# Modulated transformer block with convolution, gated linear attention and routed experts

A Trainium2 kernel in raw Bass, and a series of changes to it. Each change is traced through the code, then its result is given.

The kernel normalizes and modulates 384 tokens, runs a convolution branch and a gated linear attention branch, adds the residual, and then applies a shared expert and the top 8 of 64 routed experts per token. All SBUF buffers are views at fixed offsets of one `arena` tensor, so several views share bytes at different times, and eight PSUM banks are handed on by counters in `bank_full` and `bank_free`. Experts are ordered by token count and packed into 36 quads of 128 columns; for each quad `mark` builds `onehot`, `table` turns it into row numbers and weights, token rows are gathered from `h2_dram`, and results are scattered to `rows_dram`. Tokens that do not fit their expert's width go through spill loops. Each engine runs its own instruction stream, ordered against the others by named semaphores and, for Pool, ACT and DVE, on itself by `link`, which increments a chain semaphore and waits for it.

## The inputs

The reference program's inputs, by name, type and shape:

~~~text
x_prompt: float32 [1, 128, 1024]
x_sample: float32 [1, 256, 1024]
state_gla: float32 [1, 1, 2, 4, 128, 128]
c: float32 [1, 1024]
c_ctx: float32 [1024]
w_mod: float32 [1, 1024, 6144]
b_mod: float32 [1, 6144]
norm1_w: float32 [1, 1024]
w_in: float32 [1, 1024, 5664]
conv_w: float32 [1, 3, 512]
conv_b: float32 [1, 512]
w_decay: float32 [1, 2, 16, 512]
b_decay: float32 [1, 2, 512]
gla_norm_w: float32 [1, 4, 128]
w_br_conv: float32 [1, 512, 1024]
w_br_gla: float32 [1, 512, 1024]
w_out: float32 [1, 1024, 1024]
norm2_w: float32 [1, 1024]
w_router: float32 [1, 1024, 64]
b_router: float32 [1, 64]
w_gate_e: float32 [1, 64, 1024, 256]
w_up_e: float32 [1, 64, 1024, 256]
w_down_e: float32 [1, 64, 256, 1024]
w_gate_s: float32 [1, 1024, 256]
w_up_s: float32 [1, 1024, 256]
w_down_s: float32 [1, 256, 1024]
final_norm_w: float32 [1024]
~~~

## The kernel

This version passes the check below. Parts that the changes do not touch are left out, as marked.

~~~python
from contextlib import ExitStack
import concourse.bass as bass
from concourse import mybir
F32 = mybir.dt.float32
BF16 = mybir.dt.bfloat16
I32 = mybir.dt.int32
U8 = mybir.dt.uint8
ALU = mybir.AluOpType
ACT = mybir.ActivationFunctionType
AX = mybir.AxisListType
P = 128
D = 1024
KT = D // P
CTX = 128
LAT = 256
TOK = CTX + LAT
NT = TOK // P
SEQ_OF = [0, 1, 1]
ROWS = 128
GRID = 64
DC = 512
CT = DC // P
NH = 4
CHUNK = 64
NCH = TOK // CHUNK
RANK = 16
GATE_NORM = 16.0
NE = 64
TOPK = 8
DE = 256
ROUTED_SCALE = 2.5
EPS = 1e-6
CLAMP = 80.0 * GATE_NORM
C_U, C_GB, C_GC, C_Q, C_K, C_V, C_GO, C_LR = (512 * i for i in range(8))
C_GBC = C_LR + 2 * RANK
C_GBG = C_GBC + D
UNITS = 5
UNIT = 2048
NXS = 6
FAR = 8192.0
BIG, MIDDLE = 8, 24
def plan_quads():
    big = [[(r, 0, 128)] for r in range(BIG)]
    pairs = [[(BIG + i, 0, 96), (NE - 1 - i, 96, 32)] for i in range(MIDDLE - BIG)]
    half = (NE - MIDDLE - len(pairs)) // 2
    pairs += [[(MIDDLE + i, 0, 64), (NE - 1 - len(pairs) - i, 64, 64)] for i in range(half)]
    n = len(big) + len(pairs)
    return [big.pop(0) if -(-i * BIG // n) < -(-(i + 1) * BIG // n) else pairs.pop(0) for i in range(n)]
QUADS = plan_quads()
NQ = len(QUADS)
NARROW = NE - (MIDDLE - BIG)
SCAN = {0: [0, 1, 2, 3, 4, 5], 1: [1, 0, 5, 4, 3, 2]}
LAST = {0: CHUNK - 1, 1: 0}
MID = {0: CHUNK // 2 - 1, 1: CHUNK // 2}
def mods_after(unit):
    places = [("u", 0), ("u", 1), ("gc", 0), ("gc", 1), ("gc", 1), ("gb", 0), ("gb", 1), ("gb", 1),
              ("k", 0), ("k", 1), ("k", 1), ("q", 0), ("q", 1), ("q", 1), ("v", 1), ("v", 1)]
    return [("mod", 1 + n // KT, n % KT) for n, place in enumerate(places) if place == unit]
# ... lines 59 to 69 left out
ROW_JOBS = [(name, s, i, r + 32 * i, part) for pair in ((("bg1", 0, 1), ("bb", 64, 1)), (("ba", 0, 2), ("bg2", 64, 2)))
# ... lines 71 to 102 left out
def program(nc, x_prompt, x_sample, state_gla, c, c_ctx, w_mod, b_mod, norm1_w, w_in, conv_w, conv_b,
# ... lines 104 to 117 left out
    h2_dram = nc.dram_tensor("h2_rows", [TOK, D], F32).ap()
    rows_dram = nc.dram_tensor("expert_rows", [TOK * TOPK, D], F32).ap()
    with ExitStack() as ctx:
        def sem(name):
            return ctx.enter_context(nc.semaphore(name))
        SIZE = 53200
        arena = ctx.enter_context(nc.sbuf_tensor("arena", [P, SIZE], F32))
        banks = [ctx.enter_context(nc.psum_tensor(f"bank{i}", [P, 512], F32)) for i in range(8)]
        top = [0]
        def take(n):
            a = top[0]
            top[0] += n
            assert top[0] <= SIZE, (top[0], SIZE)
            return a
        def at(a, *shape):
            n = 1
            for s in shape:
                n *= s
            v = arena[:, a:a + n]
            if len(shape) == 2:
                return v.rearrange("p (a b) -> p a b", b=shape[1])
            if len(shape) == 3:
                return v.rearrange("p (a b c) -> p a b c", b=shape[1], c=shape[2])
            if len(shape) == 4:
                return v.rearrange("p (a b c d) -> p a b c d", b=shape[1], c=shape[2], d=shape[3])
            return v
# ... lines 144 to 172 left out
        masked = at(a_st, 2, 2, TOK)
        take(4 * 3 * UNIT - top[0])
        expert_w = at(0, NXS, 3 * UNIT)
        a_decay = take(3072)
# ... lines 177 to 190 left out
        last_w = at(a_hT, D)
        assert top[0] == NXS * 3 * UNIT
        a_cum = take(3072)
        cond_cols = at(a_cum, KT, 32)
        cum = at(a_cum, 2, NH, TOK)
        x1 = at(a_cum, NT, D)
        a_h2 = take(3072)
        qry_f = at(a_h2, 2, NH, TOK)
        norm2_rows = at(a_h2, 512)
        h2 = at(a_h2, NT, D)
        y_shared = h2
        a_x = take(4096)
        xn = at(a_x, NT, D)
        states = at(a_x, 2 * NH, 4, P)
        g2_rows = at(take(2048), 2, D)
        def score_tile(n):
            return at(a_x + 3 * NE * n, NT, NE)
        scores, biased, rest, chosen, rank = (score_tile(n) for n in range(5))
        top8 = at(a_x + 3 * NE * 5, NT, 8)
        weight_sum = at(a_x + 3 * NE * 5 + 24, NT)
# ... lines 211 to 217 left out
        actT_h = at(a_x + 2048 + 768, NT, DE)
        x_g = [at(a, D) for a in (a_x, a_x + D)]
        y_e = [at(a, D) for a in (a_x + 2 * D, a_x + 3 * D)]
        a_rows = take(1536)
        mod_rows = at(a_rows, 3, 512)
        vals = at(a_rows, NT, NE, 4)
        onehot = at(a_rows + 768, 2, NT, ROWS)
        a_z = take(512)
        wr = at(a_z, KT, NE)
        restart = at(take(TOK), TOK)
        mask = [arena[:, a:a + TOK // 4].bitcast(U8) for a in (take(TOK // 4), take(TOK // 4))]
        sel = at(take(2 * P), 2, P)
        rows_in = at(take(P), P)
        eye32 = at(take(32), 32)
        modT = at(take(96), 4, 4, 2)
        cols = at(take(44), 44)
        scale1 = at(take(16), KT, 2)
        scond = at(take(16), 2, KT)
        total = at(take(24), 24)
        a_last = at(take(48), 2, 24)
        router_b = at(take(NE), NE)
        x_T = at(a_z, KT, P)
        act_e = at(a_z + 1024, DE)
        actT_e = at(a_z + 1280, DE)
        qv = at(a_z + 1536, 2, 2, NT, 4)
        order_i = at(a_z + 1584, NE).bitcast(I32)
        wt = at(a_z + 1648, 4)
        rows_i = at(a_z + 1652, 4, 2).bitcast(I32)
        count_row = at(a_z + 1664, NE)
        room = at(a_z + 1728, NE)
        assert a_z + 1792 <= top[0]
        iota_i = at(take(P), P).bitcast(I32)
        iota1 = iota_i.bitcast(F32)
        part_i = at(take(1), 1).bitcast(I32)
        part_f = at(take(1), 1)
        far = at(take(2), 2)
        most_f = at(take(1), 1)
        most_i = at(take(1), 1).bitcast(I32)
        tok_far = at(take(2 * NT), 2, NT)
        a_before = take(64)
        before = arena[:, a_before:top[0]].bitcast(BF16)
        ones_b = arena[:, take(64):top[0]].bitcast(BF16)
        downward = at(a_before, P)
        chosen_b = arena[:, take(96):top[0]].bitcast(BF16).rearrange("p (t e) -> p t e", t=NT)
        ident = at(take(P), P)
        ones = at(take(P), P)
        stat = at(take(16), 16)
        stat2 = at(take(16), 16)
        sem_names = ("cond_in cond_zeroed lr_spread shared_in chosen_ready perm_ready order_ready vals_ready tokens_ready moe_done norm_w_in rows_in routed_ready final_sq final_sqrt final_ready mean_ready low_summed ssil_ready state_done out_done zeroed scale_ready norm2_in small_in x_in state_in wd_in lr_in mod_b_in router_in x_again_in "
                     "act_chain dve_chain pool_chain mod_unit_used "
                     "consts cond_ready sumsq xn_ready mod_ready rstd_ready "
                     "abs_ready log_ready cum_ready last_ready exp_ready fac_ready conv_done "
                     "sq_ready ro_ready sqrt_ready gla_ready merged_ready x1_ready "
                     "x1_sq x1_sqrt h2_ready h2_out").split()
        S = {n: sem(n) for n in sem_names}
# ... lines 273 to 275 left out
        def bank(job):
            return banks[bank_of[job]]
        def full(eng, job):
            eng.wait_ge(bank_full[bank_of[job]], turn_of[job] + 1)
        def last_in(b):
            return [j for j in jobs if bank_of[j] == b][-1]
        def drained(eng, job):
            eng.wait_ge(bank_free[bank_of[job]], turn_of[job] + 1)
        def free(ins, job):
            ins.then_inc(bank_free[bank_of[job]], 1)
# ... lines 286 to 298 left out
        def unit_source(u):
            if u[0] == "mod":
                return w_mod0[:, u[1] * 2048:(u[1] + 1) * 2048].rearrange("(p k) n -> k p n", k=KT)[u[2]]
            if u[0] in ("wbc", "wbg"):
                w = (w_br_conv if u[0] == "wbc" else w_br_gla)[0]
                return w[:, u[1] * 512:(u[1] + 1) * 512].rearrange("(k p) n -> p k n", p=P)
            if u[0] == "wo":
# ... lines 306 to 308 left out
        def unit_view(u):
            n = unit_at[u]
            v = ring[:, n % UNITS, :]
            if u[0] == "mod":
                return v
            if u[0] in ("wbc", "wbg"):
                return v.rearrange("p (k n) -> p k n", k=4)
            return v.rearrange("p (k n) -> p k n", k=KT)
        rows_all = arena[:, 0:NT * TOPK * D].rearrange("p (t k d) -> p t k d", t=NT, k=TOPK)
        low_rows_in = [sem(f"low_rows_in{t}") for t in range(NT)]
        high_rows_in = [sem(f"high_rows_in{t}") for t in range(NT)]
        ex_names = ("picked onehot_done tab_done rows_ready rows_seen xtr_done xT_a xT_b gu_done sil_done act_done "
                    "actp_done actT_done y_done y_a y_b").split()
        X = []
# ... lines 323 to 327 left out
        spill_ready = sem("spill_ready")
        experts = [(i, rank) for i, quad in enumerate(QUADS) for rank, off, width in quad]
        slot_of = {rank: j % NXS for j, (i, rank) in enumerate(experts)}
        turn_at = {rank: j // NXS + 1 for j, (i, rank) in enumerate(experts)}
        def tiles(quad):
            if len(quad) == 1:
                return [(0, 128, quad[0][0])]
            step = 64 if quad[0][2] == 64 else 32
            return [(off + d, step, rank) for rank, off, width in quad for d in range(0, width, step)]
        def load_expert(eng, x, e, u):
            for n, w in enumerate((w_gate_e, w_up_e)):
                eng.dma_start(expert_w[:, u, UNIT * n:UNIT * n + UNIT],
                              w[0, bass.ds(e, 1)].rearrange("a (p k) f -> p (a k f)", p=P)).then_inc(x["w_gu"][u], 16)
            eng.dma_start(expert_w[:, u, 2 * UNIT:3 * UNIT],
                          w_down_e[0, bass.ds(e, 1)].rearrange("a (p k) n -> p (a k n)", p=P)).then_inc(x["w_dn"][u], 16)
        def spill(eng, body):
            eng.wait_ge(S["tokens_ready"], 1)
            most = eng.value_load(most_i[0:1, 0:1], min_val=0, max_val=TOK)
            for c in range(TOK // ROWS):
                with eng.If(most > ROWS * c):
                    body(eng, X[1], c)
        def pick(pool, b, s, e):
            return pool.tensor_copy(qv[:, b, s], vals[:, :, bass.ds(e, 1), :].rearrange("p t e v -> p t (e v)"))
        def mark(dve, b, s, off, width, falling=False):
            numbers = downward[:, P - width:P] if falling else iota1[:, 0:width]
            return dve.tensor_tensor(onehot[:, b, :, off:off + width],
                                     numbers.unsqueeze(1).to_broadcast([P, NT, width]),
                                     qv[:, b, s, :, 0:1].to_broadcast([P, NT, width]), ALU.is_equal)
        def table(pe, b, s, off, width):
            for t in range(NT):
                ins = pe.matmul(banks[7][off:off + width, 0:4], onehot[:, b, t, off:off + width], qv[:, b, s, t, :],
                                start=(t == 0), stop=(t == NT - 1))
            return ins
        def row_numbers(dve, b):
            dve.tensor_tensor(rows_i[:, b, :], banks[7][:, 1:3], far, ALU.add)
            return dve.tensor_copy(wt[:, b:b + 1], banks[7][:, 3:4])
        bound = {}
        def gather_rows(pool, x, g, b):
            pool.sem_inc(x["rows_seen"], 1)
            pool.indirect_dma_start(out=x_g[b], out_offset=None, in_=h2_dram,
                                    in_offset=bass.IndirectOffsetOnAxis(ap=rows_i[:, g, 0:1], axis=0),
                                    bounds_check=bound["gather"], oob_is_err=False).then_inc(x["gathered"][b], 16)
        def scatter_rows(pool, x, g, b):
            pool.sem_inc(x["rows_seen"], 1)
            pool.indirect_dma_start(out=rows_dram,
                                    out_offset=bass.IndirectOffsetOnAxis(ap=rows_i[:, g, 1:2], axis=0),
                                    in_=y_e[b], in_offset=None,
                                    bounds_check=bound["scatter"], oob_is_err=False).then_inc(x["scattered"][b], 16)
        def rows_to_features(pe, b):
            for k in range(KT):
                ins = pe.transpose(banks[k // 4][:, P * (k % 4):P * (k % 4) + P], x_g[b][:, P * k:P * k + P], ident)
            return ins
        def features_a(dve):
            return dve.tensor_copy(x_T[:, 0:4, :], banks[0].rearrange("p (k s) -> p k s", s=P))
        def features_b(act):
            return act.activation(x_T[:, 4:8, :], banks[1].rearrange("p (k s) -> p k s", s=P), ACT.Copy)
        def gate_up(pe, bank, parts):
            for k in range(KT):
                for off, width, u in parts:
                    w = expert_w[:, u, 0:2 * UNIT].rearrange("p (m k f) -> p m k f", m=2, f=DE)
                    ins = pe.matmul(bank[off:off + width, :], x_T[:, k, off:off + width], w[:, :, k, :],
                                    start=(k == 0), stop=(k == KT - 1))
            return ins
        def interleaved(a):
            return a.rearrange("s (p k) -> s p k", k=2)
        act_out = act_e.rearrange("s (k p) -> s p k", k=2)
        def silu(act, bank):
            return act.activation(act_out, interleaved(bank[:, 0:DE]), ACT.Silu)
        def silu_product(dve, bank):
            return dve.tensor_tensor(act_out, act_out, interleaved(bank[:, DE:2 * DE]), ALU.mult)
        def act_to_features(pe):
            for k in range(2):
                ins = pe.transpose(banks[4][:, P * k:P * k + P], act_e[:, P * k:P * k + P], ident)
            return ins
        def act_features(act):
            return act.activation(actT_e, banks[4][:, 0:DE], ACT.Copy)
        def down(pe, parts):
            for k in range(2):
                for i in range(2):
                    for off, width, u in parts:
                        w = expert_w[:, u, 2 * UNIT:3 * UNIT].rearrange("p (k n) -> p k n", k=2)
                        ins = pe.matmul(banks[5 + i][off:off + width, :], actT_e[:, P * k + off:P * k + off + width],
                                        w[:, k, 512 * i:512 * i + 512], start=(k == 0), stop=(k == 1))
            return ins
        def weighted_a(dve, b, g):
            return dve.tensor_scalar(y_e[b][:, 0:512], banks[5][:, :], wt[:, g:g + 1], None, ALU.mult)
        def weighted_b(act, b, g):
            return act.activation(y_e[b][:, 512:1024], banks[6][:, :], ACT.Copy, scale=wt[:, g:g + 1])
# ... lines 416 to 430 left out
            def prepare(i):
                if i >= 2:
                    pool.wait_ge(x["tab_done"], i - 1)
                for s, (rank, off, width) in enumerate(QUADS[i]):
                    e = pool.value_load(order_i[0:1, rank:rank + 1], min_val=0, max_val=NE - 1)
                    ins = pick(pool, i % 2, s, e)
                ins.then_inc(x["picked"], 1)
            def gather(i):
                if i >= 2:
                    pool.wait_ge(x["xtr_done"], i - 1)
                pool.wait_ge(x["rows_ready"], i + 1)
                gather_rows(pool, x, i % 4, i % 2)
            def scatter(i):
                pool.wait_ge(x["y_a"], i + 1)
                pool.wait_ge(x["y_b"], i + 1)
                scatter_rows(pool, x, i % 4, i % 2)
# ... lines 447 to 484 left out
        def pe_loop(pe, x, look_up, transpose_x):
            for i, quad in enumerate(QUADS):
                parts = [(off, width, slot_of[rank]) for off, width, rank in tiles(quad)]
                for rank, off, width in quad:
                    pe.wait_ge(x["w_gu"][slot_of[rank]], 32 * turn_at[rank])
                pe.wait_ge(x["xT_a"], i + 1)
                pe.wait_ge(x["xT_b"], i + 1)
# ... lines 492 to 500 left out
                if i + 1 < NQ:
                    transpose_x(i + 1)
                for rank, off, width in quad:
                    pe.wait_ge(x["w_dn"][slot_of[rank]], 16 * turn_at[rank])
                pe.wait_ge(x["actT_done"], i + 1)
                if i:
# ... lines 507 to 509 left out
        def act_x_half(act, x, i):
            act.wait_ge(x["xtr_done"], i + 1)
            if i:
                act.wait_ge(x["gu_done"], i)
            features_b(act).then_inc(x["xT_b"], 1)
# ... lines 515 to 525 left out
                    act_x_half(act, x, i + 1)
                act.wait_ge(x["y_done"], i + 1)
                act.wait_ge(x["rows_ready"], i + 1)
                if i >= 2:
                    act.wait_ge(x["scattered"][i % 2], 16 * (i // 2))
                weighted_b(act, i % 2, i % 4).then_inc(x["y_b"], 1)
        def dve_experts(dve, x):
            def one_hot(i):
                dve.wait_ge(x["picked"], i + 1)
                if i >= 2:
                    dve.wait_ge(x["tab_done"], i - 1)
                for s, (rank, off, width) in enumerate(QUADS[i]):
                    ins = mark(dve, i % 2, s, off, width, rank % 2 == 1)
                ins.then_inc(x["onehot_done"], 1)
            def numbers(i):
                dve.wait_ge(x["tab_done"], i + 1)
                if i >= 4:
                    dve.wait_ge(x["scattered"][i % 2], 16 * (i // 2 - 1))
                row_numbers(dve, i % 4).then_inc(x["rows_ready"], 1)
            def x_half(i):
                dve.wait_ge(x["xtr_done"], i + 1)
                if i:
                    dve.wait_ge(x["gu_done"], i)
                features_a(dve).then_inc(x["xT_a"], 1)
            return one_hot, numbers, x_half
        def dve_loop(dve, x, link, one_hot, numbers, x_half):
            for i in range(NQ):
                if i + 2 < NQ:
                    one_hot(i + 2)
                dve.wait_ge(x["sil_done"], i + 1)
                silu_product(dve, banks[2 + i % 2]).then_inc(x["act_done"], 1)
                if i + 2 < NQ:
                    numbers(i + 2)
                if i + 1 < NQ:
                    x_half(i + 1)
                dve.wait_ge(x["y_done"], i + 1)
                if i >= 2:
                    dve.wait_ge(x["scattered"][i % 2], 16 * (i // 2))
                weighted_a(dve, i % 2, i % 4).then_inc(x["y_a"], 1)
                if i in (4, 5, 6):
                    link(dve.tensor_tensor(y_shared[:, i - 4, :], y_shared[:, i - 4, :], g2_rows[:, SEQ_OF[i - 4], :], ALU.mult))
                    link(dve.tensor_tensor(x1[:, i - 4, :], x1[:, i - 4, :], y_shared[:, i - 4, :], ALU.add))
        def sp_spill(sp, x, c):
            if c == 0:
                sp.wait_ge(spill_ready, 1)
            with sp.Fori(0, NE) as e:
                n = e + NE * c
                sp.wait_ge(x["y_done"], n + 1)
                load_expert(sp, x, e, 0)
        def pool_spill(pool, x, c):
            if c == 0:
                pool.sem_inc(spill_ready, 1)
            with pool.Fori(0, NE) as e:
                n = e + NE * c
# ... lines 580 to 618 left out
        def dve_spill(dve, x, c):
            if c == 0:
                dve.wait_ge(spill_ready, 1)
                ins = dve.tensor_tensor(vals[:, :, :, 0], vals[:, :, :, 0],
                                        room.unsqueeze(1).to_broadcast([P, NT, NE]), ALU.subtract)
            else:
                dve.wait_ge(x["y_a"], NE * c)
                ins = dve.tensor_scalar(vals[:, :, :, 0], vals[:, :, :, 0], -float(ROWS), None, ALU.add)
            ins.then_inc(x["onehot_done"], 1)
            with dve.Fori(0, NE) as e:
                n = e + NE * c
                dve.wait_ge(x["picked"], n + 1)
                mark(dve, 0, 0, 0, ROWS).then_inc(x["onehot_done"], 1)
                dve.wait_ge(x["tab_done"], n + 1)
                row_numbers(dve, 0).then_inc(x["rows_ready"], 1)
                dve.wait_ge(x["xtr_done"], n + 1)
                features_a(dve).then_inc(x["xT_a"], 1)
                dve.wait_ge(x["sil_done"], n + 1)
                silu_product(dve, banks[2]).then_inc(x["act_done"], 1)
                dve.wait_ge(x["y_done"], n + 2)
                weighted_a(dve, 0, 0).then_inc(x["y_a"], 1)
        def vector_part_a(dve, link):
            link(dve.memset(at(a_cum, KT * 32), 0.0))
            dve.sem_inc(S["cond_zeroed"], 1)
            link(dve.memset(mod_rows, 0.0))
            link(dve.memset(wd, 0.0))
            dve.sem_inc(S["zeroed"], 1)
            link(dve.memset(at(a_st, 4 * TOK), 0.0))
            link(dve.memset(at(a_mix + 1536, CT * conv_rows), 0.0))
            dve.wait_ge(S["sumsq"], 1)
            link(dve.tensor_scalar(stat[:, 3:6], stat[:, 0:3], 1.0 / D, EPS, ALU.mult, ALU.add))
            dve.sem_inc(S["rstd_ready"], 1)
            dve.wait_ge(S["sumsq"], 2)
            link(dve.reciprocal(stat2[:, 3:6], stat2[:, 0:3]))
            for t in range(NT):
                link(dve.tensor_scalar(xn[:, t, :], xn[:, t, :], stat2[:, 3 + t:4 + t], None, ALU.mult))
            dve.sem_inc(S["xn_ready"], 1)
            dve.wait_ge(S["consts"], 1)
            link(dve.tensor_copy(part_f, part_i))
            link(dve.tensor_copy(iota1, iota_i))
            link(dve.memset(far[:, 0:1], FAR))
            link(dve.memset(far[:, 1:2], TOPK * FAR))
            for t in range(NT):
                dve.tensor_scalar(tok_far[:, 0, t:t + 1], part_f, float(P * t) - FAR, None, ALU.add)
                link(dve.tensor_scalar(tok_far[:, 1, t:t + 1], part_f, float(P * t) - FAR, float(TOPK), ALU.add, ALU.mult))
            link(dve.tensor_reduce(eye32, ident.rearrange("p (q r) -> p r q", r=32), AX.X, ALU.add))
            for s in range(2):
                link(dve.tensor_scalar(sel[:, s, :], ones, eye32[:, s:s + 1], None, ALU.mult))
            dve.wait_ge(S["mod_b_in"], 16 * 8)
            def mod_bias(g):
                job = ("mod", g)
                full(dve, job)
                if g == 0:
                    ins = dve.tensor_tensor(mod_rows[:, 0, :], bank(job)[:, :], mod_rows[:, 0, :], ALU.add)
                else:
                    for q in range(4):
                        r = slice(32 * q, 32 * q + 2)
                        ins = dve.tensor_tensor(mod_rows[r, g, :], bank(job)[r, :], mod_rows[r, g, :], ALU.add)
                free(ins, job)
                drained(dve, job)
            mod_bias(0)
            dve.sem_inc(S["mod_ready"], 1)
            job = ("modT",)
            full(dve, job)
            src = bank(job)[:, :].rearrange("p (b q r) -> p q b r", b=4, q=4)
            for q in range(4):
                ins = dve.tensor_copy(modT[:, q], src[:, q, :, 0:2])
            free(ins, job)
            drained(dve, job)
            job = ("cols",)
# ... lines 689 to 692 left out
            link(dve.scalar_tensor_tensor(out=scale1, in0=modT[:, 2:4].rearrange("p q b s -> p (q b) s"), scalar=1.0,
                                          in1=cols[:, 0:8].unsqueeze(2).to_broadcast([P, KT, 2]),
                                          op0=ALU.add, op1=ALU.mult))
            dve.sem_inc(S["scale_ready"], 1)
# ... lines 697 to 721 left out
            def chunks(f, d):
                return f[:, d].rearrange("p h (c t) -> p (h c) t", t=CHUNK)
            link(dve.tensor_copy(total, chunks(cum, 1)[:, :, CHUNK - 1]))
            link(dve.tensor_tensor(chunks(zz, 1), chunks(zz, 1), chunks(cum, 1), ALU.subtract))
            link(dve.tensor_tensor(chunks(cum, 1), chunks(zz, 1),
                                   total.unsqueeze(2).to_broadcast([P, 24, CHUNK]), ALU.add))
            for d in range(2):
                b = chunks(cum, d)
                last = b[:, :, LAST[d]:LAST[d] + 1].to_broadcast([P, 24, CHUNK])
                mid = b[:, :, MID[d]:MID[d] + 1].to_broadcast([P, 24, CHUNK])
                dve.tensor_copy(a_last[:, d, :], b[:, :, LAST[d]])
                dve.tensor_tensor(chunks(tail_f, d), last, b, ALU.subtract)
# ... lines 734 to 738 left out
            def rows_of(a):
                return (a[:, 0:CTX], a[:, CTX + 2:].rearrange("p (r t) -> p r t", t=GRID + 2)[:, :, 0:GRID])
# ... lines 741 to 751 left out
            for n in range(CT):
                line = gated_u[:, n, :]
                w = conv_rows - 2
                link(dve.tensor_scalar(conv_acc[:, 0:w], line[:, 1:w + 1], cols[:, 20 + n:21 + n], cols[:, 28 + n:29 + n],
                                       ALU.mult, ALU.add))
                for tap, off in ((0, 0), (2, 2)):
                    link(dve.scalar_tensor_tensor(out=conv_acc[:, 0:w], in0=line[:, off:off + w],
                                                  scalar=cols[:, 16 + 4 * tap + n:17 + 4 * tap + n],
                                                  in1=conv_acc[:, 0:w], op0=ALU.mult, op1=ALU.add))
                drained(dve, ("gb", n))
                ctx_row, lat_rows = rows_of(conv_acc)
                dve.tensor_tensor(y_conv[:, n, 0:CTX], ctx_row, gb_sb[:, n, 0:CTX], ALU.mult)
                link(dve.tensor_tensor(y_conv[:, n, CTX:TOK].rearrange("p (r t) -> p r t", t=GRID), lat_rows,
                                       gb_sb[:, n, CTX:TOK].rearrange("p (r t) -> p r t", t=GRID), ALU.mult))
            dve.sem_inc(S["conv_done"], 1)
            mod_bias(1)
            for d in range(2):
                for n, f in enumerate((tail_f, key_f, qry_f, cum)):
                    dve.wait_ge(S["exp_ready"], 4 * d + n + 1)
                    src, job = (kT, ("k", NH - 1)) if n < 2 else (qT, ("q", NH - 1))
                    drained(dve, job)
                    dve.tensor_tensor(f[:, d], f[:, d], src, ALU.mult).then_inc(S["fac_ready"], 1)
            mod_bias(2)
            dve.wait_ge(S["state_in"], 16)
            def norms(h):
                job = ("ss", h)
                full(dve, job)
                ins = dve.tensor_scalar(rms_o[:, h, :], bank(job)[:, 0:TOK], 1.0 / P, EPS, ALU.mult, ALU.add)
                free(ins, job)
                drained(dve, job)
# ... lines 782 to 795 left out
                    def step(out, old, n):
                        return dve.scalar_tensor_tensor(out=out, in0=old, scalar=decay[n], in1=up[n],
                                                        op0=ALU.mult, op1=ALU.add)
# ... lines 799 to 822 left out
            for q in range(2):
                r = slice(32 * q, 32 * q + 2)
                link(dve.scalar_tensor_tensor(out=mod_rows[r, 2, :], in0=mod_rows[r, 2, :], scalar=1.0,
                                              in1=norm2_rows[r, :], op0=ALU.add, op1=ALU.mult))
            dve.sem_inc(S["mod_ready"], 1)
# ... lines 828 to 842 left out
            def residual(t):
                for i in range(2):
# ... lines 845 to 853 left out
                    drained(dve, job)
                    dve.tensor_tensor(x1[:, t, part], x1[:, t, part], tmp[:, n % 2, :], ALU.add).then_inc(S["x1_ready"], 1)
            def second_norm(t):
                dve.wait_ge(S["x1_sq"], 2 * t + 1)
# ... lines 858 to 861 left out
                for i in range(2):
                    drained(dve, ("ba", SEQ_OF[t], i))
                    drained(dve, ("bb", SEQ_OF[t], i))
                link(dve.scalar_tensor_tensor(out=x1n, in0=x1[:, t, :], scalar=stat2[:, 11 + t:12 + t],
                                              in1=scale2_rows[:, SEQ_OF[t], :], op0=ALU.mult, op1=ALU.mult))
                link(dve.tensor_tensor(h2[:, t, :].rearrange("s (k p) -> s p k", k=KT),
                                       x1n.rearrange("s (p k) -> s p k", k=KT),
                                       shift2_rows[:, SEQ_OF[t], :].rearrange("s (p k) -> s p k", k=KT), ALU.add))
                dve.sem_inc(S["h2_ready"], 1)
            def features(t):
                job = ("hT", t, 0)
                full(dve, job)
                free(dve.tensor_copy(hT[:, 0:4, P * t:P * t + P], bank(job).rearrange("p (k s) -> p k s", s=P)), job)
            def choose(t):
                drained(dve, ("r", t))
                link(dve.tensor_tensor(biased[:, t, :], scores[:, t, :], router_b, ALU.add))
                link(dve.max(top8[:, t, :], biased[:, t, :]))
                link(dve.match_replace(rest[:, t, :], top8[:, t, :], biased[:, t, :], -3e38))
                link(dve.tensor_tensor(chosen[:, t, :], rest[:, t, :], biased[:, t, :], ALU.not_equal))
                link(dve.tensor_copy(chosen_b[:, t, :], chosen[:, t, :]))
# ... lines 882 to 894 left out
        def vector_part_b(dve, link):
# ... lines 896 to 898 left out
            full(dve, ("cnt",))
            link(dve.scalar_tensor_tensor(out=key_row[0:NE, :], in0=bank(("cnt",))[0:NE, 0:NE], scalar=float(NE),
                                          in1=iota1[0:NE, 0:NE], op0=ALU.mult, op1=ALU.subtract))
            link(dve.scalar_tensor_tensor(out=key_col[0:NE, :], in0=bank(("cnt",))[0:NE, NE:NE + 1], scalar=float(NE),
                                          in1=part_f[0:NE, :], op0=ALU.mult, op1=ALU.subtract))
            link(dve.tensor_scalar(key_col[0:NE, :], key_col[0:NE, :], -1.0, None, ALU.add))
            link(dve.tensor_scalar(above[0:NE, :], key_row[0:NE, :], key_col[0:NE, 0:1], None, ALU.is_gt))
            link(dve.tensor_reduce(rank_col[0:NE, :], above[0:NE, :], AX.X, ALU.add))
            link(dve.tensor_scalar(perm[0:NE, :], iota1[0:NE, 0:NE], -1.0, rank_col[0:NE, 0:1], ALU.add, ALU.is_equal))
            dve.sem_inc(S["perm_ready"], 1)
            link(dve.tensor_scalar(below[0:NE, :], key_row[0:NE, :], key_col[0:NE, 0:1], None, ALU.is_lt))
            dve.sem_inc(S["perm_ready"], 1)
            free(dve.tensor_copy(count_row, bank(("cnt",))[:, 0:NE]), ("cnt",))
            job = ("pos",)
            full(dve, job)
            free(dve.scalar_tensor_tensor(out=vals[:, :, :, 0],
                                          in0=bank(job)[:, 0:NT * NE].rearrange("p (t e) -> p t e", t=NT), scalar=1.0,
                                          in1=chosen, op0=ALU.add, op1=ALU.mult), job)
            job = ("order",)
            full(dve, job)
            ins = dve.tensor_copy(order_i[0:1, :], bank(job)[0:1, 0:NE])
            free(ins, job)
            drained(dve, job)
            dve.sem_inc(S["order_ready"], 1)
            link(dve.tensor_scalar(downward, iota1, -1.0, float(P + 1), ALU.mult, ALU.add))
            for t in range(NT):
                ins = dve.tensor_tensor_scan(rank[:, t, :], ones[:, 0:NE], chosen[:, t, :], 0.0, ALU.mult, ALU.add)
            link(ins)
            link(dve.tensor_tensor(rank, rank, chosen, ALU.subtract))
            for t in range(NT):
                dve.tensor_scalar(vals[:, t, :, 1], ones[:, 0:NE], tok_far[:, 0, t:t + 1], None, ALU.mult)
                dve.tensor_scalar(vals[:, t, :, 2], rank[:, t, :], tok_far[:, 1, t:t + 1], None, ALU.add)
            link(dve.scalar_tensor_tensor(out=vals[:, :, :, 3], in0=scores, scalar=ROUTED_SCALE,
                                          in1=weight_sum.unsqueeze(2).to_broadcast([P, NT, NE]),
                                          op0=ALU.mult, op1=ALU.mult))
            dve.sem_inc(S["vals_ready"], 1)
            one_hot, numbers, x_half = dve_experts(dve, X[0])
            def shared_product(t):
                job = ("sgu", t)
                full(dve, job)
                dve.wait_ge(S["ssil_ready"], t + 1)
                ins = dve.tensor_tensor(act_h[:, t, :], act_h[:, t, :], bank(job)[:, DE:2 * DE], ALU.mult)
                free(ins, job)
                drained(dve, job)
# ... lines 943 to 945 left out
            shared_product(1)
            numbers(0)
            numbers(1)
            shared_product(2)
            dve.sem_inc(S["ssil_ready"], NT)
            job = ("ranks",)
            full(dve, job)
            link(dve.tensor_scalar(room, bank(job)[:, 0:NE], float(NARROW), 32.0, ALU.is_lt, ALU.mult))
            link(dve.tensor_tensor(count_row, count_row, room, ALU.subtract))
            for edge in (MIDDLE, BIG):
                ins = dve.tensor_scalar(above, bank(job)[:, 0:NE], float(edge), 32.0, ALU.is_lt, ALU.mult)
                if edge == BIG:
                    free(ins, job)
                    drained(dve, job)
                else:
                    link(ins)
                link(dve.tensor_tensor(room, room, above, ALU.add))
# ... lines 963 to 973 left out
            for job in jobs[-6:]:
                drained(dve, job)
            dve_loop(dve, X[0], link, one_hot, numbers, x_half)
            spill(dve, dve_spill)
            def joined(t):
# ... lines 979 to 1004 left out
        def _(sp):
# ... lines 1006 to 1032 left out
            for t in range(NT):
                sp.wait_ge(S["final_ready"], t + 1)
                dst = y_prompt[0] if t == 0 else y_sample[0, P * (t - 1):P * t, :]
                sp.dma_start(dst, x1[:, t, :]).then_inc(S["out_done"], 16)
            sp.wait_ge(S["out_done"], 16 * 4)
        @block.gpsimd
        def _(pool):
            count = [0]
            def link(ins):
                count[0] += 1
                ins.then_inc(S["pool_chain"], 1)
                pool.wait_ge(S["pool_chain"], count[0])
# ... lines 1045 to 1074 left out
        def _(act):
            count = [0]
            def link(ins):
                count[0] += 1
                ins.then_inc(S["act_chain"], 1)
                act.wait_ge(S["act_chain"], count[0])
            act.dma_start(xn[:, 0, :], x_prompt[0]).then_inc(S["x_in"], 16)
            act.dma_start(xn[:, 1:3, :], x_sample[0].rearrange("(t p) d -> p t d", p=P)).then_inc(S["x_in"], 16)
            act.wait_ge(S["cond_in"], 32)
            act.wait_ge(S["cond_zeroed"], 1)
            link(act.activation(cond_cols[:, :, 0:2], scond.rearrange("p s k -> p k s"), ACT.Silu))
            link(act.activation(scond, scond, ACT.Silu))
            act.sem_inc(S["cond_ready"], 1)
            loads = [(0, norm1_w[0], 8), (8, norm2_w[0], 8), (28, conv_b[0], 4)]
            for r, src, n in loads:
                act.dma_start(rows_in[r:r + n, :], src.rearrange("(r q) -> r q", q=P)).then_inc(S["small_in"], 16)
            act.dma_start(rows_in[16:28, :], conv_w[0].rearrange("w (r q) -> (w r) q", q=P)).then_inc(S["small_in"], 16)
            act.dma_start(rows_in[32:36, :], gla_norm_w[0]).then_inc(S["small_in"], 16)
            act.dma_start(rows_in[36:44, :], b_decay[0].rearrange("w (r q) -> (w r) q", q=P)).then_inc(S["small_in"], 16)
            act.dma_start(lrw[:, :, 0, :], w_in0[:, C_LR:C_LR + 2 * RANK].rearrange("(k p) n -> p k n", p=P)).then_inc(S["lr_in"], 16)
            act.wait_ge(S["zeroed"], 1)
            bm = b_mod[0].rearrange("(g q n) -> q g n", g=3, q=4)
            for q in range(4):
                for s in range(2):
                    r = 32 * q + s
                    act.dma_start(mod_rows[r:r + 1, :, :], bm[q:q + 1]).then_inc(S["mod_b_in"], 16)
            for h in range(NH):
                for d in range(2):
# ... lines 1103 to 1113 left out
            act.dma_start(state0, state_gla[0, 0].rearrange("w h k v -> k (w h) v")).then_inc(S["state_in"], 16)
            act.dma_start(router_b, b_router.to_broadcast([P, NE])).then_inc(S["router_in"], 16)
            act.dma_start(wr, w_router[0].rearrange("(p k) n -> p k n", p=P)).then_inc(S["router_in"], 16)
            act.wait_ge(S["scale_ready"], 1)
# ... lines 1118 to 1163 left out
            act.activation(rms_o, rms_o, ACT.Sqrt).then_inc(S["sqrt_ready"], 1)
            act.dma_start(x1[:, 0, :], x_prompt[0]).then_inc(S["x_again_in"], 16)
            act.dma_start(x1[:, 1:3, :], x_sample[0].rearrange("(t p) d -> p t d", p=P)).then_inc(S["x_again_in"], 16)
            for q in range(2):
                for s in range(2):
# ... lines 1169 to 1172 left out
            def gate(name, dst):
                for n in range(KT):
                    full(act, (name, n))
                    free(act.activation(dst[:, n, :], bank((name, n))[:, 0:TOK], ACT.Sigmoid), (name, n))
# ... lines 1177 to 1184 left out
            def second_norm(t):
                act.wait_ge(S["x1_ready"], 2 * t + 2)
                link(act.activation(junk, x1[:, t, :], ACT.Square, accum_out=stat[:, 8 + t:9 + t]))
                act.sem_inc(S["x1_sq"], 1)
                act.wait_ge(S["x1_sqrt"], t + 1)
                link(act.activation(stat2[:, 8 + t:9 + t], stat[:, 11 + t:12 + t], ACT.Sqrt))
                act.sem_inc(S["x1_sq"], 1)
            def features(t, i):
                job = ("hT", t, i)
                full(act, job)
                free(act.activation(hT[:, 4 * i:4 * i + 4, P * t:P * t + P], bank(job).rearrange("p (k s) -> p k s", s=P),
                                    ACT.Copy), job)
            def router_scores(t):
                job = ("r", t)
                full(act, job)
                free(act.activation(scores[:, t, :], bank(job)[:, 0:NE], ACT.Sigmoid), job)
# ... lines 1201 to 1222 left out
            act_experts(act, X[0])
            act.dma_start(last_w, final_norm_w.unsqueeze(0).to_broadcast([P, D])).then_inc(S["norm_w_in"], 16)
            spill(act, act_spill)
            act.activation(stat2[:, 15:16], ones[:, 0:1], ACT.Sqrt)
# ... lines 1227 to 1235 left out
            def arrived(u):
                n = unit_at[u]
                pe.wait_ge(unit_in[n % UNITS], 16 * (n // UNITS + 1))
            def start(job):
                if turn_of[job]:
                    pe.wait_ge(bank_free[bank_of[job]], turn_of[job])
                return bank(job)
            def finish(ins, job):
                ins.then_inc(bank_full[bank_of[job]], 1)
# ... lines 1245 to 1273 left out
            def transpose_in(k):
                job = ("xT", k)
                ps = start(job)
                for t in range(NT):
                    ins = pe.transpose(ps[:, P * t:P * t + P], xn[:, t, P * k:P * k + P], ident)
                finish(ins, job)
# ... lines 1280 to 1336 left out
            def sums(h):
                job = ("ss", h)
                ps = start(job)
                pe.wait_ge(S["sq_ready"], h + 1)
                finish(pe.matmul(ps[:, 0:TOK], ones, squares[:, h % 2, :], start=True, stop=True), job)
# ... lines 1342 to 1431 left out
            def shared_gate_up(t):
                job = ("sgu", t)
                ps = start(job)
                for k in range(KT):
                    ins = pe.matmul(ps[:, :], hT[:, k, P * t:P * t + P],
                                    shared_w[:, 0:2, DE * k:DE * k + DE], start=(k == 0), stop=(k == KT - 1))
                finish(ins, job)
# ... lines 1439 to 1504 left out
        def _(dve):
            count = [0]
            def link(ins):
                count[0] += 1
                ins.then_inc(S["dve_chain"], 1)
                dve.wait_ge(S["dve_chain"], count[0])
            vector_part_a(dve, link)
            vector_part_b(dve, link)
_INS = ["x_prompt", "x_sample", "state_gla", "c", "c_ctx", "w_mod", "b_mod", "norm1_w", "w_in", "conv_w", "conv_b",
        "w_decay", "b_decay", "gla_norm_w", "w_br_conv", "w_br_gla", "w_out", "norm2_w", "w_router", "b_router",
        "w_gate_e", "w_up_e", "w_down_e", "w_gate_s", "w_up_s", "w_down_s", "final_norm_w"]
_OUTS = [((1, CTX, D), "float32"), ((1, LAT, D), "float32"), ((1, 1, 2, NH, P, P), "float32")]
def kernel(**inputs):
# ... lines 1518 to 1523 left out
    for name in _INS:
        a = _np.ascontiguousarray(inputs[name])
        arrays[f"in_{name}_dram"] = a
        args.append(nc.dram_tensor(f"in_{name}_dram", a.shape, _mybir.dt.from_np(a.dtype), kind="ExternalInput").ap())
    for i, (shape, dtype) in enumerate(_OUTS):
        dt = _mybir.dt.from_np(_np.dtype(dtype))
        args.append(nc.dram_tensor(f"out_{i}_dram", shape, dt, kind="ExternalOutput").ap())
# ... lines 1531 to 1534 left out
~~~

## The check

Each version is built for the chip and then run in the instruction-level simulator with its race detector on. The run must end, and the outputs must be finite and agree with the reference within bounds. A version can fail by a data race (a PSUM bank conflict among them), a semaphore race, a deadlock, NaN or inf, wrong values, a read of memory that it has not written, or a refusal by the build. The simulator fills memory that was never written with NaN and refuses most reads of bytes that still belong to an earlier tile.

## Change 1, to the kernel above

~~~diff
--- before.py
+++ after.py
@@ -254,10 +254,8 @@
         most_f = at(take(1), 1)
         most_i = at(take(1), 1).bitcast(I32)
         tok_far = at(take(2 * NT), 2, NT)
-        a_before = take(64)
-        before = arena[:, a_before:top[0]].bitcast(BF16)
+        before = arena[:, take(64):top[0]].bitcast(BF16)
         ones_b = arena[:, take(64):top[0]].bitcast(BF16)
-        downward = at(a_before, P)
         chosen_b = arena[:, take(96):top[0]].bitcast(BF16).rearrange("p (t e) -> p t e", t=NT)
         ident = at(take(P), P)
         ones = at(take(P), P)
@@ -348,10 +346,9 @@
                     body(eng, X[1], c)
         def pick(pool, b, s, e):
             return pool.tensor_copy(qv[:, b, s], vals[:, :, bass.ds(e, 1), :].rearrange("p t e v -> p t (e v)"))
-        def mark(dve, b, s, off, width, falling=False):
-            numbers = downward[:, P - width:P] if falling else iota1[:, 0:width]
+        def mark(dve, b, s, off, width):
             return dve.tensor_tensor(onehot[:, b, :, off:off + width],
-                                     numbers.unsqueeze(1).to_broadcast([P, NT, width]),
+                                     iota1[:, 0:width].unsqueeze(1).to_broadcast([P, NT, width]),
                                      qv[:, b, s, :, 0:1].to_broadcast([P, NT, width]), ALU.is_equal)
         def table(pe, b, s, off, width):
             for t in range(NT):
@@ -535,7 +532,7 @@
                 if i >= 2:
                     dve.wait_ge(x["tab_done"], i - 1)
                 for s, (rank, off, width) in enumerate(QUADS[i]):
-                    ins = mark(dve, i % 2, s, off, width, rank % 2 == 1)
+                    ins = mark(dve, i % 2, s, off, width)
                 ins.then_inc(x["onehot_done"], 1)
             def numbers(i):
                 dve.wait_ge(x["tab_done"], i + 1)
@@ -920,7 +917,6 @@
             free(ins, job)
             drained(dve, job)
             dve.sem_inc(S["order_ready"], 1)
-            link(dve.tensor_scalar(downward, iota1, -1.0, float(P + 1), ALU.mult, ALU.add))
             for t in range(NT):
                 ins = dve.tensor_tensor_scan(rank[:, t, :], ones[:, 0:NE], chosen[:, t, :], 0.0, ALU.mult, ALU.add)
             link(ins)
~~~

The change removes the buffer `downward` and its write, and `mark` now compares every expert's positions with `iota1[:, 0:width]`, whatever the parity of its rank. Two things are to be checked: whether each odd-ranked expert's columns of `onehot` still select every position from 1 to `width` exactly once, and whether the `rank` scans remain ordered after the writes of `chosen` without the removed `link`.

`vals[:, :, :, 0]` is the `("pos",)` product plus 1.0, times `chosen`: a chosen token carries its position counted from 1, any other token 0. `iota1` also counts from 1, as `perm` shows by adding -1.0 before comparing with `rank_col`. For an odd rank of width 32, 64, 96 or 128, column `off + j` therefore matches position `j + 1`. Each position from 1 to `width` is selected in one column, and 0 in none. `table` takes token row, scatter row and weight from that same column, so rising order serves all three.

Inside `choose(t)` the write of `chosen[:, t, :]` is wrapped in `link`, and so is the copy to `chosen_b`. Each `link` holds DVE until its own instruction has completed. `choose` belongs to `vector_part_a`, which ends before `vector_part_b` starts, so all three writes are complete before the first `tensor_tensor_scan`.

The deleted call takes away one increment and its own wait together. `count[0]` is counted while the program is built, so later links still match `dve_chain`.

Verdict: it passes the check.

Result: the version passed the check.

## Change 2, to the kernel above

~~~diff
--- before.py
+++ after.py
@@ -227,7 +227,9 @@
         restart = at(take(TOK), TOK)
         mask = [arena[:, a:a + TOK // 4].bitcast(U8) for a in (take(TOK // 4), take(TOK // 4))]
         sel = at(take(2 * P), 2, P)
-        rows_in = at(take(P), P)
+        a_rows_in = take(P)
+        rows_in = at(a_rows_in, P)
+        downward = at(a_rows_in, P)
         eye32 = at(take(32), 32)
         modT = at(take(96), 4, 4, 2)
         cols = at(take(44), 44)
@@ -254,10 +256,8 @@
         most_f = at(take(1), 1)
         most_i = at(take(1), 1).bitcast(I32)
         tok_far = at(take(2 * NT), 2, NT)
-        a_before = take(64)
-        before = arena[:, a_before:top[0]].bitcast(BF16)
+        before = arena[:, take(64):top[0]].bitcast(BF16)
         ones_b = arena[:, take(64):top[0]].bitcast(BF16)
-        downward = at(a_before, P)
         chosen_b = arena[:, take(96):top[0]].bitcast(BF16).rearrange("p (t e) -> p t e", t=NT)
         ident = at(take(P), P)
         ones = at(take(P), P)
@@ -764,6 +764,7 @@
                 link(dve.tensor_tensor(y_conv[:, n, CTX:TOK].rearrange("p (r t) -> p r t", t=GRID), lat_rows,
                                        gb_sb[:, n, CTX:TOK].rearrange("p (r t) -> p r t", t=GRID), ALU.mult))
             dve.sem_inc(S["conv_done"], 1)
+            link(dve.tensor_scalar(downward, iota1, -1.0, float(P + 1), ALU.mult, ALU.add))
             mod_bias(1)
             for d in range(2):
                 for n, f in enumerate((tail_f, key_f, qry_f, cum)):
@@ -920,7 +921,6 @@
             free(ins, job)
             drained(dve, job)
             dve.sem_inc(S["order_ready"], 1)
-            link(dve.tensor_scalar(downward, iota1, -1.0, float(P + 1), ALU.mult, ALU.add))
             for t in range(NT):
                 ins = dve.tensor_tensor_scan(rank[:, t, :], ones[:, 0:NE], chosen[:, t, :], 0.0, ALU.mult, ALU.add)
             link(ins)
~~~

The change moves `downward` from the bytes of `before` and `ones_b` to those of `rows_in`, and moves its write from `vector_part_b` to just after `conv_done`. Two things are to be checked: whether every load into `rows_in` and every read of it is finished before that write, and whether `downward` stays intact from there until the last `mark` with `falling` set.

The loads into `rows_in` fill rows 0 to 43, and the `("cols",)` job turns them into `cols`. `scale1` and the convolution taps read `cols` on DVE ahead of `conv_done`, so the loads and their transposition are over when `downward` is written. `iota1` was finished under its own `link`.

After `a_z` come 512 words, `restart` 384, `mask` 192 and `sel` 256, so `rows_in` occupies `a_z + 1344` to `a_z + 1472`. `actT_e = at(a_z + 1280, DE)` occupies `a_z + 1280` to `a_z + 1536` and covers it. `act_features` writes `actT_e` for every quad. Trip 0 of `dve_loop` ends behind `y_done` of quad 0, whose `down` has read `actT_e`. Trip 1 then calls `one_hot(3)`.

`QUADS[3]` holds ranks 10 and 61. Rank 61 is falling and reads `downward[:, 96:128]`, now activations, which do not match integer positions. Its columns stay 0, `row_numbers` yields 8192 and 65536, and the bounds check drops them. Later odd ranks fare the same, so their rows of `rows_dram` are collected unwritten, as NaN.

Verdict: it produces NaN or inf.

Result: the version produced NaN or inf.

~~~text
NonfiniteError: expert_rows has 235520 nan elements, 44.921875%
~~~

## Change 3, to the kernel above

~~~diff
--- before.py
+++ after.py
@@ -227,7 +227,9 @@
         restart = at(take(TOK), TOK)
         mask = [arena[:, a:a + TOK // 4].bitcast(U8) for a in (take(TOK // 4), take(TOK // 4))]
         sel = at(take(2 * P), 2, P)
-        rows_in = at(take(P), P)
+        a_rows_in = take(P)
+        rows_in = at(a_rows_in, P)
+        downward = at(a_rows_in, P)
         eye32 = at(take(32), 32)
         modT = at(take(96), 4, 4, 2)
         cols = at(take(44), 44)
@@ -254,10 +256,8 @@
         most_f = at(take(1), 1)
         most_i = at(take(1), 1).bitcast(I32)
         tok_far = at(take(2 * NT), 2, NT)
-        a_before = take(64)
-        before = arena[:, a_before:top[0]].bitcast(BF16)
+        before = arena[:, take(64):top[0]].bitcast(BF16)
         ones_b = arena[:, take(64):top[0]].bitcast(BF16)
-        downward = at(a_before, P)
         chosen_b = arena[:, take(96):top[0]].bitcast(BF16).rearrange("p (t e) -> p t e", t=NT)
         ident = at(take(P), P)
         ones = at(take(P), P)
@@ -920,7 +920,6 @@
             free(ins, job)
             drained(dve, job)
             dve.sem_inc(S["order_ready"], 1)
-            link(dve.tensor_scalar(downward, iota1, -1.0, float(P + 1), ALU.mult, ALU.add))
             for t in range(NT):
                 ins = dve.tensor_tensor_scan(rank[:, t, :], ones[:, 0:NE], chosen[:, t, :], 0.0, ALU.mult, ALU.add)
             link(ins)
~~~

The change places `downward` on the bytes of `rows_in` instead of those of `before` and `ones_b`, and deletes the `tensor_scalar` in `vector_part_b` that writes it. Two things are to be checked: whether the bytes of `downward` hold the numbers `P` down to 1 when `mark` reads them, and whether `before` and `ones_b` keep their offsets and contents for the matmuls that read them.

The loads into `rows_in` cover rows 0 to 8, 8 to 16, 16 to 28, 28 to 32, 32 to 36 and 36 to 44. They fill 44 partitions with norm, convolution and decay parameters. The deleted `tensor_scalar` was the instruction that put numbers into `downward` on all 128 partitions.

`QUADS[1]` holds ranks 8 and 63. Rank 63 is odd, so `one_hot(1)` calls `mark` with `falling` set and width 32, which reads `downward[:, 96:128]` on all `P` partitions. `numbers(1)` waits for `tab_done` to reach 2, so `one_hot(1)` runs before `dve_loop`. `actT_e`, at `a_z + 1280` to `a_z + 1536`, also covers these bytes, but it is first written after `silu_product` of quad 0 inside that loop. At the read, partitions 44 to 127 are unwritten, and the first 44 hold parameters rather than 32 down to 1.

`before` and `ones_b` are still taken as 64 words each in the same order, so they keep their offsets, and `downward` no longer overlaps them. The read in `mark` is the fault: it touches memory without contents.

Verdict: it reads memory that it has not written, or goes out of bounds.

Result: the version read memory that it had not written, or went out of bounds.

~~~text
RuntimeError: Attempt to read data for sbuf tensor arena (id: 6) accessed memory that's partially uninitialized
~~~
